# Prompt attention: softmax normalisation moved to GpSimd, PE transposes with a single fp32 value product, double-buffered V, unrolled pair walk

A Trainium2 kernel in raw Bass, reviewed for correctness before it was run.

## The reference

~~~python
import jax, jax.numpy as jnp
from jax import lax
import numpy as np
D_MODEL = 1024
BATCH = 1
SEQ = 1024
DEPTH = 1
DEC_BATCH = 8
DEC_SEQ = 8
PAST_LEN = 2048
PAGE_SIZE = 128
HEAD_DIM = 64
MLA_HEADS = 8
MLA_Q_RANK = 256
MLA_KV_RANK = 128
MLA_NOPE = 64
MLA_ROPE = 32
MLA_V = 64
DIL_HEADS = 8
DIL_PAIRS = ((128, 1), (512, 4), (2048, 16))
MAX_WINDOW = 2048
D_MIX = MLA_HEADS * MLA_V + DIL_HEADS * HEAD_DIM
IN_COLS = MLA_Q_RANK + MLA_KV_RANK + MLA_ROPE + 3 * DIL_HEADS * HEAD_DIM
D_FF = 2816
CONV_W = 3
ROPE_THETA = 10000.0
EPS = 1e-6
Q_BLOCK = 128
NEG = -1e30
MLA_SCALE = (MLA_NOPE + MLA_ROPE) ** -0.5
DIL_SCALE = HEAD_DIM ** -0.5
kernel_name = "hymba_mla_dilated_swa_convffn_step"
def _rmsnorm(x, g):
    xf = x.astype(jnp.float32)
    y = xf * lax.rsqrt(jnp.mean(xf * xf, axis=-1, keepdims=True) + EPS)
    return (y * g.astype(jnp.float32)).astype(x.dtype)
def _rope(x, pos):
    half = x.shape[-1] // 2
    inv = ROPE_THETA ** (-jnp.arange(half, dtype=jnp.float32) / half)
    ang = pos.astype(jnp.float32)[:, None] * inv[None, :]
    cos = jnp.cos(ang)[:, None, :]
    sin = jnp.sin(ang)[:, None, :]
    xf = x.astype(jnp.float32)
    x1, x2 = xf[..., :half], xf[..., half:]
    return jnp.concatenate([x1 * cos - x2 * sin, x2 * cos + x1 * sin], axis=-1).astype(x.dtype)
def _softmax_lse(s):
    m = jnp.max(s, axis=-1, keepdims=True)
    e = jnp.exp(s - m)
    den = jnp.sum(e, axis=-1, keepdims=True)
    return e / den, (m + jnp.log(den))[..., 0]
def _project(xn, pos, w_in, g_q_a, w_q_b, g_kv_a):
    B, S, _ = xn.shape
    z = xn @ w_in
    o1 = MLA_Q_RANK
    o2 = o1 + MLA_KV_RANK
    o3 = o2 + MLA_ROPE
    dw = DIL_HEADS * HEAD_DIM
    cq = _rmsnorm(z[..., :o1], g_q_a)
    q = (cq @ w_q_b).reshape(B, S, MLA_HEADS, MLA_NOPE + MLA_ROPE)
    q_nope = q[..., :MLA_NOPE]
    q_rope = _rope(q[..., MLA_NOPE:], pos)
    ckv = _rmsnorm(z[..., o1:o2], g_kv_a)
    kr = _rope(z[..., o2:o3][:, :, None, :], pos)[:, :, 0, :]
    dq = _rope(z[..., o3:o3 + dw].reshape(B, S, DIL_HEADS, HEAD_DIM), pos)
    dk = _rope(z[..., o3 + dw:o3 + 2 * dw].reshape(B, S, DIL_HEADS, HEAD_DIM), pos)
    dv = z[..., o3 + 2 * dw:].reshape(B, S, DIL_HEADS, HEAD_DIM)
    return q_nope, q_rope, ckv, kr, dq, dk, dv
def _mla_prompt(q_nope, q_rope, ckv, kr, w_uk, w_uv):
    B, S, H, _ = q_nope.shape
    k_nope = jnp.einsum("bsc,chd->bshd", ckv, w_uk.reshape(MLA_KV_RANK, H, MLA_NOPE))
    v = jnp.einsum("bsc,chd->bshd", ckv, w_uv.reshape(MLA_KV_RANK, H, MLA_V))
    nb = S // Q_BLOCK
    qn = q_nope.reshape(B, nb, Q_BLOCK, H, MLA_NOPE).transpose(1, 0, 2, 3, 4)
    qr = q_rope.reshape(B, nb, Q_BLOCK, H, MLA_ROPE).transpose(1, 0, 2, 3, 4)
    kpos = jnp.arange(S)
    def block(args):
        qn_b, qr_b, j = args
        s = (jnp.einsum("bqhd,bkhd->bhqk", qn_b, k_nope)
             + jnp.einsum("bqhr,bkr->bhqk", qr_b, kr)).astype(jnp.float32) * MLA_SCALE
        qpos = j * Q_BLOCK + jnp.arange(Q_BLOCK)
        s = jnp.where(kpos[None, :] <= qpos[:, None], s, NEG)
        p = jax.nn.softmax(s, axis=-1)
        return jnp.einsum("bhqk,bkhd->bqhd", p.astype(v.dtype), v)
    o = lax.map(block, (qn, qr, jnp.arange(nb)))
    return o.transpose(1, 0, 2, 3, 4).reshape(B, S, H * MLA_V)
def _mla_sample(q_nope, q_rope, ckv, kr, cache_ckv, cache_kr, page_table, w_uk, w_uv):
    DB, T, H, _ = q_nope.shape
    past_c = cache_ckv[page_table].reshape(DB, -1, MLA_KV_RANK)
    past_r = cache_kr[page_table].reshape(DB, -1, MLA_ROPE)
    P = past_c.shape[1]
    c_all = jnp.concatenate([past_c, ckv], axis=1)
    r_all = jnp.concatenate([past_r, kr], axis=1)
    q_lat = jnp.einsum("bthd,chd->bthc", q_nope, w_uk.reshape(MLA_KV_RANK, H, MLA_NOPE))
    s = (jnp.einsum("bthc,bsc->bhts", q_lat, c_all)
         + jnp.einsum("bthr,bsr->bhts", q_rope, r_all)).astype(jnp.float32) * MLA_SCALE
    mask = jnp.arange(P + T)[None, :] <= (P + jnp.arange(T))[:, None]
    p = jax.nn.softmax(jnp.where(mask, s, NEG), axis=-1)
    o_lat = jnp.einsum("bhts,bsc->bthc", p.astype(c_all.dtype), c_all)
    o = jnp.einsum("bthc,chd->bthd", o_lat, w_uv.reshape(MLA_KV_RANK, H, MLA_V))
    return o.reshape(DB, T, H * MLA_V)
def _dil_branch_prompt(q, k, v, window, dil):
    B, S, H, Dh = q.shape
    L = S // dil
    blk = window // dil
    nb = -(-L // blk)
    Lp = nb * blk
    N = B * dil
    def sub(a):
        return a.reshape(B, L, dil, H, Dh).transpose(0, 2, 1, 3, 4).reshape(N, L, H, Dh)
    qs = jnp.pad(sub(q), ((0, 0), (0, Lp - L), (0, 0), (0, 0))).reshape(N, nb, blk, H, Dh)
    kp = jnp.pad(sub(k), ((0, 0), (blk, Lp - L), (0, 0), (0, 0))).reshape(N, nb + 1, blk, H, Dh)
    vp = jnp.pad(sub(v), ((0, 0), (blk, Lp - L), (0, 0), (0, 0))).reshape(N, nb + 1, blk, H, Dh)
    kb = jnp.concatenate([kp[:, :-1], kp[:, 1:]], axis=2)
    vb = jnp.concatenate([vp[:, :-1], vp[:, 1:]], axis=2)
    s = jnp.einsum("nbqhd,nbkhd->nbhqk", qs, kb).astype(jnp.float32) * DIL_SCALE
    qi = jnp.arange(blk)[:, None] + blk
    ki = jnp.arange(2 * blk)[None, :]
    dist = qi - ki
    kpos = jnp.arange(nb)[:, None, None] * blk + ki[None] - blk
    valid = (dist >= 0) & (dist <= blk) & (kpos >= 0)
    p, lse = _softmax_lse(jnp.where(valid[None, :, None], s, NEG))
    o = jnp.einsum("nbhqk,nbkhd->nbqhd", p.astype(vb.dtype), vb)
    o = o.reshape(B, dil, Lp, H, Dh)[:, :, :L].transpose(0, 2, 1, 3, 4).reshape(B, S, H, Dh)
    lse = lse.transpose(0, 1, 3, 2).reshape(B, dil, Lp, H)[:, :, :L].transpose(0, 2, 1, 3).reshape(B, S, H)
    return o, lse
def _combine_dil(outs, lses):
    wts = jax.nn.softmax(jnp.stack(lses, axis=0), axis=0)
    o = jnp.einsum("gbsh,gbshd->bshd", wts.astype(outs[0].dtype), jnp.stack(outs, axis=0))
    return o.reshape(o.shape[0], o.shape[1], -1)
def _dil_prompt(q, k, v):
    outs, lses = [], []
    for window, dil in DIL_PAIRS:
        o, lse = _dil_branch_prompt(q, k, v, window, dil)
        outs.append(o)
        lses.append(lse)
    return _combine_dil(outs, lses)
def _dil_sample(q, k, v, win_k, win_v):
    DB, T, H, Dh = q.shape
    Wb = win_k.shape[1]
    k_all = jnp.concatenate([win_k, k], axis=1)
    v_all = jnp.concatenate([win_v, v], axis=1)
    outs, lses = [], []
    for window, dil in DIL_PAIRS:
        nk = window // dil + 1
        idx = Wb + jnp.arange(T)[:, None] - dil * jnp.arange(nk)[None, :]
        valid = idx >= 0
        idx_c = jnp.maximum(idx, 0)
        kg = k_all[:, idx_c]
        vg = v_all[:, idx_c]
        s = jnp.einsum("bthd,btkhd->bthk", q, kg).astype(jnp.float32) * DIL_SCALE
        p, lse = _softmax_lse(jnp.where(valid[None, :, None, :], s, NEG))
        outs.append(jnp.einsum("bthk,btkhd->bthd", p.astype(vg.dtype), vg))
        lses.append(lse)
    return _combine_dil(outs, lses)
def _conv_ffn(xn, conv_state, w_gate, w_up, conv_w, conv_b, w_down):
    T = xn.shape[1]
    g = xn @ w_gate
    u = xn @ w_up
    gp = jnp.concatenate([conv_state, g], axis=1)
    gc = conv_b + sum(conv_w[j] * gp[:, j:j + T] for j in range(CONV_W))
    y = (jax.nn.silu(gc) * u) @ w_down
    return y, gp[:, -(CONV_W - 1):]
def _block(x, pos, conv_state, mla_fn, dil_fn, g_attn, w_in, g_q_a, w_q_b, g_kv_a, w_out,
           g_ffn, w_gate, w_up, conv_w, conv_b, w_down):
    xn = _rmsnorm(x, g_attn)
    q_nope, q_rope, ckv, kr, dq, dk, dv = _project(xn, pos, w_in, g_q_a, w_q_b, g_kv_a)
    o = jnp.concatenate([mla_fn(q_nope, q_rope, ckv, kr), dil_fn(dq, dk, dv)], axis=-1)
    h = x + o @ w_out
    y, conv_new = _conv_ffn(_rmsnorm(h, g_ffn), conv_state, w_gate, w_up, conv_w, conv_b, w_down)
    return h + y, ckv, kr, dk, dv, conv_new
def setup_inputs(seed: int = 0) -> dict:
    key = jax.random.key(seed)
    ks = jax.random.split(key, 32)
    f32 = jnp.float32
    def nrm(k, shape, scale):
        return jax.random.normal(k, shape, f32) * scale
    def gain(k, shape):
        return 1.0 + 0.05 * jax.random.normal(k, shape, f32)
    n_pages = PAST_LEN // PAGE_SIZE
    n_pool = (DEC_BATCH * n_pages * 5) // 4
    w_buf = min(MAX_WINDOW, PAST_LEN)
    page_table = jax.random.permutation(ks[0], n_pool)[:DEC_BATCH * n_pages].reshape(DEC_BATCH, n_pages).astype(jnp.int32)
    return {
        "x_prompt": nrm(ks[1], (BATCH, SEQ, D_MODEL), 1.0),
        "x_sample": nrm(ks[2], (DEC_BATCH, DEC_SEQ, D_MODEL), 1.0),
        "cache_kv_latent": nrm(ks[3], (DEPTH, n_pool, PAGE_SIZE, MLA_KV_RANK), 1.0),
        "cache_k_rope": nrm(ks[4], (DEPTH, n_pool, PAGE_SIZE, MLA_ROPE), 1.0),
        "state_win_k": nrm(ks[5], (DEPTH, DEC_BATCH, w_buf, DIL_HEADS, HEAD_DIM), 1.0),
        "state_win_v": nrm(ks[6], (DEPTH, DEC_BATCH, w_buf, DIL_HEADS, HEAD_DIM), 1.0),
        "state_ffn_conv": nrm(ks[7], (DEPTH, DEC_BATCH, CONV_W - 1, D_FF), 1.0),
        "page_table": page_table,
        "g_attn": gain(ks[8], (DEPTH, D_MODEL)),
        "w_in": nrm(ks[9], (DEPTH, D_MODEL, IN_COLS), D_MODEL ** -0.5),
        "g_q_a": gain(ks[10], (DEPTH, MLA_Q_RANK)),
        "w_q_b": nrm(ks[11], (DEPTH, MLA_Q_RANK, MLA_HEADS * (MLA_NOPE + MLA_ROPE)), MLA_Q_RANK ** -0.5),
        "g_kv_a": gain(ks[12], (DEPTH, MLA_KV_RANK)),
        "w_uk": nrm(ks[13], (DEPTH, MLA_KV_RANK, MLA_HEADS * MLA_NOPE), MLA_KV_RANK ** -0.5),
        "w_uv": nrm(ks[14], (DEPTH, MLA_KV_RANK, MLA_HEADS * MLA_V), MLA_KV_RANK ** -0.5),
        "w_out": nrm(ks[15], (DEPTH, D_MIX, D_MODEL), D_MIX ** -0.5),
        "g_ffn": gain(ks[16], (DEPTH, D_MODEL)),
        "w_gate": nrm(ks[17], (DEPTH, D_MODEL, D_FF), D_MODEL ** -0.5),
        "w_up": nrm(ks[18], (DEPTH, D_MODEL, D_FF), D_MODEL ** -0.5),
        "conv_w": nrm(ks[19], (DEPTH, CONV_W, D_FF), CONV_W ** -0.5),
        "conv_b": nrm(ks[20], (DEPTH, D_FF), 0.01),
        "w_down": nrm(ks[21], (DEPTH, D_FF, D_MODEL), D_FF ** -0.5),
        "g_final": gain(ks[22], (D_MODEL,)),
    }
def reference(x_prompt, x_sample, cache_kv_latent, cache_k_rope, state_win_k, state_win_v, state_ffn_conv,
              page_table, g_attn, w_in, g_q_a, w_q_b, g_kv_a, w_uk, w_uv, w_out, g_ffn, w_gate, w_up,
              conv_w, conv_b, w_down, g_final):
    B, S, _ = x_prompt.shape
    DB, T, _ = x_sample.shape
    past_len = page_table.shape[1] * cache_kv_latent.shape[2]
    w_prompt = min(MAX_WINDOW, S)
    w_buf = state_win_k.shape[2]
    pos_p = jnp.arange(S, dtype=jnp.int32)
    pos_s = past_len + jnp.arange(T, dtype=jnp.int32)
    conv_zero = jnp.zeros((B, CONV_W - 1, D_FF), x_prompt.dtype)
    xp, xs = x_prompt, x_sample
    p_ckv, p_kr, p_wk, p_wv, p_conv = [], [], [], [], []
    s_ckv, s_kr, s_wk, s_wv, s_conv = [], [], [], [], []
    for l in range(DEPTH):
        shared = (g_attn[l], w_in[l], g_q_a[l], w_q_b[l], g_kv_a[l], w_out[l],
                  g_ffn[l], w_gate[l], w_up[l], conv_w[l], conv_b[l], w_down[l])
        xp, ckv, kr, dk, dv, cnew = _block(
            xp, pos_p, conv_zero,
            lambda qn, qr, c, r: _mla_prompt(qn, qr, c, r, w_uk[l], w_uv[l]),
            _dil_prompt, *shared)
        p_ckv.append(ckv)
        p_kr.append(kr)
        p_wk.append(dk[:, -w_prompt:])
        p_wv.append(dv[:, -w_prompt:])
        p_conv.append(cnew)
        xs, ckv, kr, dk, dv, cnew = _block(
            xs, pos_s, state_ffn_conv[l],
            lambda qn, qr, c, r: _mla_sample(qn, qr, c, r, cache_kv_latent[l], cache_k_rope[l], page_table, w_uk[l], w_uv[l]),
            lambda q, k, v: _dil_sample(q, k, v, state_win_k[l], state_win_v[l]),
            *shared)
        s_ckv.append(ckv)
        s_kr.append(kr)
        s_wk.append(jnp.concatenate([state_win_k[l], dk], axis=1)[:, -w_buf:])
        s_wv.append(jnp.concatenate([state_win_v[l], dv], axis=1)[:, -w_buf:])
        s_conv.append(cnew)
    y_prompt = _rmsnorm(xp, g_final)
    y_sample = _rmsnorm(xs, g_final)
    return (y_prompt, y_sample,
            jnp.stack(p_ckv), jnp.stack(p_kr), jnp.stack(p_wk), jnp.stack(p_wv), jnp.stack(p_conv),
            jnp.stack(s_ckv), jnp.stack(s_kr), jnp.stack(s_wk), jnp.stack(s_wv), jnp.stack(s_conv))
_drawn_inputs = setup_inputs
def setup_inputs(seed=0):
    import zlib
    import numpy as np
    out = dict(_drawn_inputs(seed))
    spreads = {}
    factors = {'cache_k_rope': 3.695, 'g_q_a': 8.0, 'conv_b': 8.0}
    for name, (base, spread) in spreads.items():
        noise = np.random.default_rng([zlib.crc32(name.encode()), seed]).standard_normal(out[name].shape)
        drawn = base * np.exp(spread * noise) if base else spread * noise
        out[name] = __import__('jax').numpy.asarray(drawn.astype(out[name].dtype))
    for name, factor in factors.items():
        out[name] = (out[name] * factor).astype(out[name].dtype)
    return out
~~~

## The kernel before

This version passed the check below.

Parts that the change does not touch are left out, as marked.

~~~python
import concourse.bass as bass
from concourse import mybir
from contextlib import ExitStack
import numpy as np
F32 = mybir.dt.float32
F32R = mybir.dt.float32r
I32 = mybir.dt.int32
ALU = mybir.AluOpType
ACT = mybir.ActivationFunctionType
AX = mybir.AxisListType
P = 128
D_MODEL = 1024
SEQ = 1024
DEC_B = 8
DEC_T = 8
PAST = 2048
PAGE = 128
HEADS = 8
HD = 64
Q_RANK = 256
KV_RANK = 128
NOPE = 64
ROPE = 32
QK = NOPE + ROPE
D_FF = 2816
CONV_W = 3
EPS = 1e-6
NEG = -1e30
HUGE = 3e38
MLA_SCALE = QK ** -0.5
DIL_SCALE = HD ** -0.5
DIL_PAIRS = ((128, 1), (512, 4), (2048, 16))
THETA = 10000.0
PT = SEQ // P
NT = PT + 1
NS = DEC_B * DEC_T
TOK = SEQ + NS
KC = D_MODEL // P
HW = HEADS * HD
PAGES = PAST // PAGE
PAIRS = HEADS // 2
FC = D_FF // P
G0 = Q_RANK + KV_RANK + ROPE
GROUPS = ((0, G0), (G0, HW), (G0 + HW, HW), (G0 + 2 * HW, HW))
IN_COLS = G0 + 3 * HW
RD, RM = HD // 2, ROPE // 2
ROT = 3 * RD + 3 * RM
FAR_ROWS = (PAST - 512) // 16
NEAR = 4
WIN_KEYS = DEC_T * FAR_ROWS + 512 + DEC_T
def full(t):
    return t[tuple(slice(None) for _ in t.shape)]
def shape_tables():
    f = np.float32
    pos = np.concatenate([np.arange(SEQ), np.tile(PAST + np.arange(DEC_T), DEC_B)]).astype(f)
# ... lines 56 to 70 left out
    t = np.tile(np.arange(DEC_T), HEADS)[:, None]
# ... lines 72 to 117 left out
def project(nc, sem, io):
    ctx = ExitStack()
    with ctx:
        sb = lambda n, s, d=F32: ctx.enter_context(nc.sbuf_tensor(n, s, d))
        ps = lambda n, s: ctx.enter_context(nc.psum_tensor(n, s, F32))
# ... lines 123 to 154 left out
        S = {n: sem(n) for n in (
# ... lines 156 to 174 left out
        SLOTS = 4
# ... lines 176 to 183 left out
        def _(sp):
# ... lines 185 to 202 left out
            def store(t, ap, dst, ready, done, count=1):
                sp.wait_ge(S[ready], t.n * count + count)
                sp.dma_start(dst, ap).then_inc(S[done], 16)
            def stores(t):
                row = bass.ds(t.n * P, P)
# ... lines 208 to 251 left out
        def _(pool):
            nc.gpsimd.memset(half, -0.5).then_inc(S["p_half"], 1)
            nc.gpsimd.memset(eps, EPS).then_inc(S["p_half"], 1)
            pool.wait_ge(S["p_half"], 2)
            def rows_root(t):
                pool.wait_ge(S["x_ms"], t.n + 1)
                nc.gpsimd.tensor_tensor(xms, xms, eps[:, 0:1], ALU.add).then_inc(S["x_eps"], 1)
                pool.wait_ge(S["x_eps"], t.n + 1)
                nc.gpsimd.tensor_tensor(xrs, xms, half[:, 0:1], ALU.pow).then_inc(S["x_rs"], 1)
            def main(t):
                pool.wait_ge(S["c_ms"], t.n + 1)
                nc.gpsimd.tensor_tensor(cms, cms, eps, ALU.add).then_inc(S["c_eps"], 1)
                pool.wait_ge(S["c_eps"], t.n + 1)
                nc.gpsimd.tensor_tensor(crs, cms, half, ALU.pow).then_inc(S["c_rs"], 1)
                if not ends(t):
                    rows_root(t.after_next())
# ... lines 268 to 338 left out
        def _(dve):
            def weights(a, b):
                for n in range(a, b):
                    dve.wait_ge(S["w_hi"], n + 1)
                    nc.vector.tensor_tensor(flat(loads[n][2], n), slot(n), flat(loads[n][1], n).bitcast(F32),
                                            ALU.subtract).then_inc(S["w_lo"], 1)
            def normalize(t):
                if t.first:
                    dve.wait_ge(S["p_const"], 64)
                dve.wait_ge(S["x_rs"], t.n + 1)
                nc.vector.scalar_tensor_tensor(out=xn[:], in0=x[t.odd][:], scalar=xrs, in1=g_x[:],
                                               op0=ALU.mult, op1=ALU.mult).then_inc(S["xn_ok"], 1)
            def prep(t):
                for i in range(2):
                    dve.wait_ge(S["xT_hi"], t.n * 2 + (i + 1))
                    nc.vector.tensor_tensor(xT_l[t.odd][:, 4 * i:4 * i + 4, :], xp[i][:],
                                            xT_h[t.odd][:, 4 * i:4 * i + 4, :].bitcast(F32),
                                            ALU.subtract).then_inc(S["xT_lo"], 1)
            def rotate(src, out, tmp_a, tmp_b, table, half_n, a_sem, a_n, ok_sem):
                c = table[:, 0:2 * half_n].unsqueeze(1).broadcast_to([P, src.shape[1], 2 * half_n])
                s = table[:, 2 * half_n:3 * half_n].unsqueeze(1).broadcast_to([P, src.shape[1], half_n])
                nc.vector.tensor_tensor(tmp_a, src, c, ALU.mult).then_inc(S[a_sem], 1)
                nc.vector.tensor_tensor(tmp_b[:, :, 0:half_n], src[:, :, half_n:], s, ALU.mult).then_inc(S[a_sem], 1)
                nc.vector.tensor_tensor(tmp_b[:, :, half_n:], src[:, :, 0:half_n], s, ALU.mult).then_inc(S[a_sem], 1)
                dve.wait_ge(S[a_sem], a_n)
                nc.vector.tensor_tensor(out[:, :, 0:half_n], tmp_a[:, :, 0:half_n], tmp_b[:, :, 0:half_n],
                                        ALU.subtract).then_inc(S["sink"], 1)
                nc.vector.tensor_tensor(out[:, :, half_n:], tmp_a[:, :, half_n:], tmp_b[:, :, half_n:],
                                        ALU.add).then_inc(S[ok_sem], 1)
            def main(t):
                heads = lambda ap: ap.rearrange("p (h c) -> p h c", h=HEADS)
                dve.wait_ge(S["c_rs"], t.n + 1)
                nc.vector.scalar_tensor_tensor(out=cn[:, 0:Q_RANK], in0=zp[0][:, 0:Q_RANK], scalar=crs[:, 0:1],
                                               in1=g_c[:, 0:Q_RANK], op0=ALU.mult, op1=ALU.mult).then_inc(S["sink"], 1)
                nc.vector.scalar_tensor_tensor(out=cn[:, Q_RANK:], in0=zp[0][:, Q_RANK:Q_RANK + KV_RANK],
                                               scalar=crs[:, 1:2], in1=g_c[:, Q_RANK:], op0=ALU.mult,
                                               op1=ALU.mult).then_inc(S["cn_ok"], 1)
                if not t.first:
                    dve.wait_ge(S["o_kr"], t.n * 16)
# ... lines 378 to 382 left out
                for i, ok in enumerate(("dq_ok", "dk_ok")):
# ... lines 384 to 392 left out
                    if i == 0:
                        dve.wait_ge(S["cT_hi"], t.n + 1)
                        nc.vector.tensor_tensor(cT_l[:], cp[:, 0:3 * P].rearrange("p (a b) -> p a b", a=3),
                                                cT_h[:].bitcast(F32), ALU.subtract).then_inc(S["cT_lo"], 1)
                if not ends(t):
                    normalize(t.after_next())
# ... lines 399 to 411 left out
        def _(pe):
            def prep(t):
# ... lines 414 to 416 left out
                for i in range(2):
# ... lines 418 to 421 left out
                    last.then_inc(S["xT_ps"], 1)
            def product(out, terms, done):
                n = len(terms) * 3
                i = 0
# ... lines 426 to 429 left out
                if done:
                    last.then_inc(S[done], 1)
            def group(t, g):
                c0, n = GROUPS[g]
# ... lines 434 to 463 left out
                                                  wkv_l[:, c0:c0 + 512])], done)
            staged(pe, prep, main)
def prompt_attention(nc, sem, io):
    ctx = ExitStack()
    with ctx:
        sb = lambda n, s, d=F32: ctx.enter_context(nc.sbuf_tensor(n, s, d))
        ps = lambda n, s: ctx.enter_context(nc.psum_tensor(n, s, F32))
        qn = sb("a_qn", [P, PT, 2 * QK])
        kn = sb("a_kn", [P, PT, 2 * QK])
        vn = sb("a_vn", [P, PT, 2 * HD])
        qh, ql, kh, kl = (sb(n, [P, 2, SEQ], F32R) for n in ("a_qh", "a_ql", "a_kh", "a_kl"))
        vh, vl = (sb(n, [P, PT, 2 * HD], F32R) for n in ("a_vh", "a_vl"))
        ph, pl = (sb(n, [P, PT, 2, P], F32R) for n in ("a_ph", "a_pl"))
        pr = sb("a_pr", [P, 2, 2, SEQ])
        ot = sb("a_ot", [P, SEQ])
        table = [sb("a_causal", [P, SEQ]), sb("a_dilated", [P, SEQ])]
        ident = sb("a_ident", [P, P])
        nm = sb("a_nm", [P, 2, 2])
        den = sb("a_den", [P, 2, 2])
        rden = sb("a_rden", [P, 2, 2])
        diag = sb("a_diag", [P, 2, 2, P])
        sp_ = [ps(f"a_s{h}", [P, SEQ]) for h in range(2)]
        TB = 3
        tp = [ps(f"a_t{i}", [P, 2, 2, P]) for i in range(TB)]
        out_ps = ps("a_o", [P, 2, 2, P])
        op = [out_ps[:, i] for i in range(2)]
        S = {n: sem("a_" + n) for n in (
            "const q_in k_in v_in s_ps neg_go tr_ps tr_hi tr_lo k_lo swap v_hi v_lo neg exp recip norm t_ps t_hi t_lo "
            "o_ps o_half o_ev o_out").split()}
        GROUP = PAIRS * PT
        TR = {0: 8, 1: 4}
        units = [(j + 2) // 2 for j in range(PT)]
        before = [sum(units[:j]) for j in range(PT)]
        UNITS = sum(units)
        assert UNITS % TB == 2
        done_s, done_t = [0, GROUP], [0, PAIRS * UNITS]
        done_tr = [0, PAIRS * TR[0]]
        class At:
            def __init__(self, kind, n, start):
                self.kind, self.n = kind, n
                self.start = start
                self.steps = n * PT + done_s[kind]
                self.units = n * UNITS + done_t[kind]
                self.trs = n * TR[kind] + done_tr[kind]
                self.pair = n + PAIRS * kind
        def walk(eng, prep, steps):
            prep[0](At(0, 0, True))
            prep[1](At(0, 0, True))
            first = True
            for kind in range(2):
                if first:
                    steps(At(0, 0, True), At(0, 1, False))
                    with eng.Fori(1, PAIRS - 1) as n:
                        steps(At(0, n, False), At(0, n + 1, False))
                    steps(At(0, PAIRS - 1, False), At(1, 0, False))
                    first = False
                else:
                    with eng.Fori(0, PAIRS - 1) as n:
                        steps(At(1, n, False), At(1, n + 1, False))
                    steps(At(1, PAIRS - 1, False), None)
        def shapes(kind):
            return (QK, MLA_SCALE) if kind == 0 else (HD, DIL_SCALE)
        def parts(kind, part):
            if kind == 0:
                return [(part, h, f) for h in range(2) for f in range(2)]
            return [(part, 0, f) for f in range(2)]
        block = ctx.enter_context(nc.Block())
        @block.sync
        def _(sp):
            def load(a):
                d = QK if a.kind == 0 else HD
                c = bass.ds(a.n * 2 * d, 2 * d)
                cv = bass.ds(a.n * 2 * HD, 2 * HD)
                rows = lambda ap: ap.rearrange("(j p) c -> p j c", p=P)
                q, k, v = (io["s_q"], io["s_k"], io["s_v"]) if a.kind == 0 else (io["s_dq"], io["p_win_k"], io["p_win_v"])
                if not a.start:
                    sp.wait_ge(S["tr_ps"], a.trs)
                sp.dma_start(qn[:, :, 0:2 * d], rows(q[0:SEQ])[:, :, c]).then_inc(S["q_in"], 16)
                sp.dma_start(kn[:, :, 0:2 * d], rows(k[0:SEQ])[:, :, c]).then_inc(S["k_in"], 16)
                if not a.start:
                    sp.wait_ge(S["v_lo"], a.pair)
                sp.dma_start(vn[:], rows(v[0:SEQ])[:, :, cv]).then_inc(S["v_in"], 16)
            sp.dma_start(ident[:], io["ident"]).then_inc(S["const"], 16)
            sp.dma_start(table[0][:], io["causal"]).then_inc(S["const"], 16)
            sp.dma_start(table[1][:], io["dilated"]).then_inc(S["const"], 16)
            load(At(0, 0, True))
            def steps(a, b):
                if b is not None:
                    load(b)
                sp.wait_ge(S["o_ev"], a.steps + PT)
                sp.dma_start(io["s_o"][bass.ds(a.pair, 1), :, 0:SEQ].rearrange("o p t -> p (o t)"), ot[:])\
                    .then_inc(S["o_out"], 16)
            walk(sp, [lambda a: None] * 2, steps)
            sp.wait_ge(S["o_out"], 16 * 2 * PAIRS)
        @block.gpsimd
        def _(pool):
            def turn(b, done):
                pool.wait_ge(S["v_hi"], b + 1)
                nc.gpsimd.tensor_tensor(vl[:], vn[:], vh[:].bitcast(F32), ALU.subtract).then_inc(S["v_lo"], 1)
                pool.wait_ge(S["s_ps"], done)
                rows = lambda ap, r: ap[bass.ds(b, 1)].rearrange("o s c -> (o s) c")[r, :]
                for src, dst in (("state_win_k", "s_win_k"), ("state_win_v", "s_win_v")):
                    pool.dma_start(rows(io[dst], slice(0, PAST - DEC_T)), rows(io[src], slice(DEC_T, PAST)))\
                        .then_inc(io["moved"], 16)
            turn(0, 2)
            with pool.Fori(1, DEC_B) as b:
                turn(b, b * (2 * PT) + 2)
        @block.scalar
        def _(act):
            def prep(part):
                def run(a):
                    rows = shapes(a.kind)[0]
                    for i, (what, h, f) in enumerate(parts(a.kind, part)):
                        n = part * len(parts(a.kind, part)) + i
                        act.wait_ge(S["tr_ps"], a.trs + (n + 1))
                        bank = sp_[i // 2][:, (i % 2) * 512:(i % 2 + 1) * 512]
                        cols = slice(f * 512, f * 512 + 512)
                        if a.kind == 0:
                            nc.scalar.copy((qh, kh)[what][0:QK, h, cols], bank[0:QK]).then_inc(S["tr_hi"], 1)
                        else:
                            for e in range(2):
                                src = bank[e * HD:(e + 1) * HD]
                                if what == 1:
                                    nc.scalar.copy(kl[HD:P, e, cols], src).then_inc(S["swap"], 1)
                                last = nc.scalar.copy((qh, kh)[what][0:HD, e, cols], src)
                                last.then_inc(S["tr_hi"], 1)
                    if part == 1:
                        act.wait_ge(S["v_in"], a.pair * 16 + 16)
                        if not a.start:
                            act.wait_ge(S["o_ps"], a.steps)
                        nc.scalar.copy(vh[:], vn[:]).then_inc(S["v_hi"], 1)
                return run
            def exp(a, s):
                for h in range(2):
                    act.wait_ge(S["neg"], (a.steps + s) * 2 + (h + 1))
                    w = (s + 1) * P
                    p = pr[:, s % 2, h, 0:w]
                    nc.scalar.activation(p, p, ACT.Exp, bias=nm[:, s % 2, h:h + 1], scale=-1.0,
                                         accum_out=den[:, s % 2, h:h + 1]).then_inc(S["exp"], 1)
            def out(a, s):
                act.wait_ge(S["o_ps"], a.steps + (s + 1))
                if s == 0 and not a.start:
                    act.wait_ge(S["o_out"], a.pair * 16)
                nc.scalar.copy(ot[0:HD, s * P:(s + 1) * P], op[s % 2][0:HD, 0, :]).then_inc(S["o_half"], 1)
                nc.scalar.copy(ot[HD:P, s * P:(s + 1) * P], op[s % 2][HD:P, 1, :]).then_inc(S["o_ev"], 1)
            def high(a, s):
                for u in range(units[s]):
                    k = min(2, s + 1 - 2 * u)
                    act.wait_ge(S["t_ps"], a.units + (before[s] + u + 1))
                    if s == 0 and u == 0 and not a.start:
                        act.wait_ge(S["o_ps"], a.steps)
                    elif u == 0 and s:
                        act.wait_ge(S["o_ps"], a.steps + s)
                    nc.scalar.copy(ph[:, 2 * u:2 * u + k], tp[(before[s] + u) % TB][:, 0:k]).then_inc(S["t_hi"], 1)
            def steps(a, b):
                exp(a, 0)
                exp(a, 1)
                for s in range(PT):
                    if s:
                        out(a, s - 1)
                    high(a, s)
                    if s + 2 < PT:
                        exp(a, s + 2)
# ... lines 627 to 631 left out
        def _(dve):
            dve.wait_ge(S["const"], 48)
            def prep(part):
                def run(a):
                    for i, (what, h, f) in enumerate(parts(a.kind, part)):
# ... lines 637 to 640 left out
                        if a.kind == 0:
                            dve.wait_ge(S["tr_hi"], a.trs + (n + 1))
                            nc.vector.tensor_tensor(lo[0:QK, h, cols], bank[0:QK], hi[0:QK, h, cols].bitcast(F32),
                                                    ALU.subtract).then_inc(S["tr_lo"], 1)
                            continue
                        for e in range(2):
                            dve.wait_ge(S["tr_hi"], (a.n * TR[1] + n) * 2 + (PAIRS * TR[0] + e + 1))
                            nc.vector.tensor_tensor(hi[HD:P, e, cols], bank[e * HD:(e + 1) * HD],
                                                    hi[0:HD, e, cols].bitcast(F32), ALU.subtract)\
                                .then_inc(S[("tr_lo", "k_lo")[what]], 1)
                            if what == 1:
                                dve.wait_ge(S["k_lo"], a.n * 4 + (2 * i + e + 1))
                                nc.vector.tensor_copy(lo[0:HD, e, cols], hi[HD:P, e, cols]).then_inc(S["tr_lo"], 1)
                return run
            def neg(a, s):
                w = (s + 1) * P
                for h in range(2):
                    dve.wait_ge(S["s_ps"], (a.steps + s) * 2 + (h + 1))
                    if s >= 2:
                        dve.wait_ge(S["t_ps"], a.units + before[s - 1])
                    elif not a.start:
                        dve.wait_ge(S["t_ps"], a.units)
                    dve.sem_inc(S["neg_go"])
                    nc.vector.tensor_tensor_reduce(
                        out=pr[:, s % 2, h, 0:w], in0=sp_[h][:, 0:w], in1=table[a.kind][:, SEQ - w:SEQ],
                        scale=-shapes(a.kind)[1], scalar=HUGE, op0=ALU.add, op1=ALU.min,
                        accum_out=nm[:, s % 2, h:h + 1]).then_inc(S["neg"], 1)
            def norm(a, s):
                if s >= 2:
                    dve.wait_ge(S["t_ps"], a.units + before[s - 1])
                elif not a.start:
                    dve.wait_ge(S["t_ps"], a.units)
                dve.wait_ge(S["exp"], (a.steps + s) * 2 + 2)
                nc.vector.reciprocal(rden[:, s % 2, :], den[:, s % 2, :]).then_inc(S["recip"], 1)
                dve.wait_ge(S["recip"], a.steps + (s + 1))
                for h in range(2):
                    nc.vector.tensor_scalar(diag[:, s % 2, h, :], ident[:], rden[:, s % 2, h:h + 1], None, ALU.mult)\
                        .then_inc(S["norm"], 1)
            def low(a, s):
                for u in range(units[s]):
                    k = min(2, s + 1 - 2 * u)
                    dve.wait_ge(S["t_hi"], a.units + (before[s] + u + 1))
                    nc.vector.tensor_tensor(pl[:, 2 * u:2 * u + k], tp[(before[s] + u) % TB][:, 0:k],
                                            ph[:, 2 * u:2 * u + k].bitcast(F32), ALU.subtract).then_inc(S["t_lo"], 1)
            def steps(a, b):
                if a.start:
                    dve.wait_ge(S["const"], 48)
                neg(a, 0)
                neg(a, 1)
                norm(a, 0)
                for s in range(PT):
                    low(a, s)
                    if s + 1 < PT:
                        norm(a, s + 1)
                    if s + 2 < PT:
                        neg(a, s + 2)
                    if s >= PT - 2 and b is not None:
                        prep(s - (PT - 2))(b)
            walk(dve, [prep(0), prep(1)], steps)
        @block.tensor
        def _(pe):
            def prep(part):
                def run(a):
                    if a.start and part == 0:
                        pe.wait_ge(S["const"], 48)
                    pe.wait_ge(S[("q_in", "k_in")[part]], a.pair * 16 + 16)
                    for i, (what, h, f) in enumerate(parts(a.kind, part)):
                        src = (qn, kn)[what]
                        if not (a.start and part == 0):
                            if part == 0:
                                pe.wait_ge(S["neg"], a.steps * 2)
                            else:
                                pe.wait_ge(S["tr_lo"], a.pair * 8 + 4)
                        bank = sp_[i // 2][:, (i % 2) * 512:(i % 2 + 1) * 512]
                        for j in range(4):
# ... lines 716 to 718 left out
                            else:
                                last = nc.tensor.transpose(bank[:, j * P:(j + 1) * P],
                                                           src[:, 4 * f + j, 0:2 * HD], ident[:])
                        last.then_inc(S["tr_ps"], 1)
                return run
            def scores(a, s):
                rows = slice(s * P, (s + 1) * P)
                if s == 0:
                    pe.wait_ge(S["tr_lo"], a.pair * 8 + 8)
                else:
                    pe.wait_ge(S["neg"], (a.steps + s) * 2)
                for h in range(2):
                    for c in range((s + 4) // 4):
# ... lines 732 to 740 left out
                        for i, (x, y) in enumerate(terms):
                            last = nc.tensor.matmul(out, x[r, h, rows], y[r, h, cols], start=(i == 0),
                                                    stop=(i == len(terms) - 1))
                    last.then_inc(S["s_ps"], 1)
            def turn(a, s):
                pe.wait_ge(S["norm"], (a.steps + s) * 2 + 2)
                for u in range(units[s]):
                    k = min(2, s + 1 - 2 * u)
                    g = before[s] + u
                    if g >= TB or not a.start:
                        pe.wait_ge(S["t_lo"], a.units + (g - (TB - 1) if g >= TB else (-1, 0, 0)[g]))
                    for i in range(k):
                        for h in range(2):
                            last = nc.tensor.matmul(tp[(before[s] + u) % TB][:, i, h, :],
                                                    pr[:, s % 2, h, (2 * u + i) * P:(2 * u + i + 1) * P],
                                                    diag[:, s % 2, h, :], start=True, stop=True)
                    last.then_inc(S["t_ps"], 1)
            def value(a, s):
                if s == 0:
                    pe.wait_ge(S["v_lo"], a.pair + 1)
                if s or not a.start:
                    pe.wait_ge(S["o_ev"], a.steps + s)
                for u in range(units[s]):
                    pe.wait_ge(S["t_lo"], a.units + (before[s] + u + 1))
                    for kb in range(2 * u, min(2 * u + 2, s + 1)):
                        for i, (x, y) in enumerate(((vh, ph), (vh, pl), (vl, ph))):
                            last = nc.tensor.matmul(op[s % 2][:], x[:, kb, :], y[:, kb], start=(kb == 0 and i == 0),
                                                    stop=(kb == s and i == 2))
                last.then_inc(S["o_ps"], 1)
            def steps(a, b):
                scores(a, 0)
                scores(a, 1)
                for s in range(PT):
                    turn(a, s)
                    if s + 2 < PT:
                        scores(a, s + 2)
                    if s >= PT - 2 and b is not None:
# ... lines 778 to 780 left out
def sample_latent_attention(nc, sem, io):
    H = PAGES // 4
    ctx = ExitStack()
    with ctx:
        sb = lambda n, s, d=F32: ctx.enter_context(nc.sbuf_tensor(n, s, d))
        ps = lambda n, s: ctx.enter_context(nc.psum_tensor(n, s, F32))
# ... lines 787 to 826 left out
        S = {n: sem("m_" + n) for n in (
# ... lines 828 to 831 left out
        CH = H + 1
        latent = [a.rearrange("p (i b t) -> p b i t", i=PAIRS, b=DEC_B)
                  for a in (op[:, 0:PAIRS * NS], ptp[:, 0:PAIRS].rearrange("p i n -> p (i n)"))]
        def fetch(eng, t, to, cache, done):
            for j in range(PAGES):
                page = eng.value_load(pages[0:1, bass.ds(t.n * PAGES + j, 1)], min_val=0,
                                      max_val=io[cache].shape[0] - 1)
                eng.dma_start(to[t.odd][:, j, :], io[cache][bass.ds(page, 1)].rearrange("o p c -> p (o c)"))\
                    .then_inc(S[f"{done}{t.odd}"], 16)
        mine = lambda ap, e: ap[:].rearrange("p b (i e t) -> p e b i t", i=PAIRS, e=2)[:, e]
        @block.sync
        def _(sp):
            sp.dma_start(pages[:], io["page_table"].unsqueeze(0)).then_inc(S["pages"], 16)
            sp.dma_start(ident[:], io["ident"]).then_inc(S["const"], 16)
            sp.dma_start(fresh[:], io["fresh"]).then_inc(S["const"], 16)
            sp.dma_start(wuk[:], io["w_uk"]).then_inc(S["q_in"], 16)
            sp.dma_start(q[:], io["s_q"][SEQ:TOK, :].rearrange("t (h c) -> t h c", h=HEADS)).then_inc(S["q_in"], 16)
            sp.dma_start(cw[:], io["s_kv_latent"]).then_inc(S["new_in"], 16)
            sp.dma_start(rw[:], io["s_k_rope"]).then_inc(S["new_in"], 16)
# ... lines 851 to 859 left out
            sp.wait_ge(S["fin_ev"], 2)
            sp.dma_start(io["s_o"].rearrange("k p t -> p k t")[:, 0:PAIRS, SEQ:TOK], oT[:]).then_inc(S["stored"], 16)
            sp.wait_ge(S["stored"], 16)
        @block.gpsimd
# ... lines 864 to 872 left out
        def _(act):
            act.wait_ge(S["q_in"], 32)
            nc.scalar.copy(qn[:], q[:, :, 0:NOPE]).then_inc(S["qn_ok"], 1)
            nc.scalar.copy(q3[:, :, 0:ROPE], q[:, :, NOPE:]).then_inc(S["q3_h"], 1)
# ... lines 877 to 894 left out
            def values(t):
                act.wait_ge(S[f"c_in{t.odd}"], t.half * 16 * PAGES + 16 * PAGES)
                if not t.first and not t.second:
                    act.wait_ge(S["o_ps"], t.n - 1)
                nc.scalar.copy(c_h[t.odd][:], c[t.odd][:]).then_inc(S["c_h"], 1)
            def new_rows(t):
                act.wait_ge(S["n_l"], 1)
                if not t.first:
                    act.wait_ge(S["o_ps"], t.n)
                new = lambda ap: ap[:, bass.ds(t.n, 1), :].rearrange("p a n -> p (a n)").bitcast(F32)
                nc.scalar.copy(nb_h[:], new(cn_h)).then_inc(S["nb"], 1)
                nc.scalar.copy(nb_l[:], new(cn_l)).then_inc(S["nb"], 1)
            def prep(t):
                if not t.first:
                    act.wait_ge(S["s_ps"], t.n * CH)
                else:
                    act.wait_ge(S["pre2_h"], 2)
# ... lines 912 to 919 left out
                if not t.first:
                    act.wait_ge(S["tr_ps"], t.n * H)
                nc.scalar.copy(r3[:, :, 0:ROPE], r[t.odd][:]).then_inc(S["r3_h"], 1)
                nc.scalar.copy(r3[:, :, 2 * ROPE:], r[t.odd][:]).then_inc(S["r3_h"], 1)
                for h in range(H):
                    cols = slice(h * 512, h * 512 + 512)
                    act.wait_ge(S["tc_ps"], t.n * H + (h + 1))
                    nc.scalar.copy(cT_h[:, cols].rearrange("p (a b) -> p a b", a=4), tcp[h % 2][:]).then_inc(S["tc_h"], 1)
                    act.wait_ge(S["tr_ps"], t.n * H + (h + 1))
                    nc.scalar.copy(rT[:, cols].rearrange("p (a b) -> p a b", a=4), trp[0:3 * ROPE]).then_inc(S["tr_ev"], 1)
                    if h == 1:
                        values(t)
                if not t.first:
                    high(t.back)
                act.wait_ge(S["min"], t.n + 1)
                nc.scalar.activation(pr[t.odd][:], pr[t.odd][:], ACT.Exp, bias=st[:, t.odd, 5:6], scale=-1.0,
                                     accum_out=st[:, t.odd, 6:7]).then_inc(S["exp"], 1)
            def high(t):
                act.wait_ge(S["pt_ps"], t.n * 2 + 1)
                if not t.first:
                    act.wait_ge(S["o_ps"], t.n)
                nc.scalar.copy(pT_h[:, 0:8], ptp[:, 0:8]).then_inc(S["pt_h"], 1)
                act.wait_ge(S["pt_ps"], t.n * 2 + 2)
# ... lines 943 to 945 left out
            def main(t):
                if t.last:
                    high(t)
                act.wait_ge(S["o_ps"], t.n + 1)
                b = bass.ds(t.n * DEC_T, DEC_T)
                nc.scalar.copy(ol_h[:, :, b], op[:, 0:NS].rearrange("p (h t) -> p h t", h=HEADS)).then_inc(S["o_h"], 1)
            staged(act, prep, main, DEC_B)
            act.wait_ge(S["fin_ps"], 1)
            o = scp[0][:].rearrange("p (i e n) -> p i e n", i=PAIRS, e=2)
            nc.scalar.copy(oT[0:HD], o[0:HD, :, 0]).then_inc(S["fin_ev"], 1)
            nc.scalar.copy(oT[HD:P], o[HD:P, :, 1]).then_inc(S["fin_ev"], 1)
        @block.vector
        def _(dve):
            dve.wait_ge(S["const"], 32)
            nc.vector.memset(zero[:], 0.0).then_inc(S["zeros"], 1)
            for a in (qb_h, qb_l, qrb):
# ... lines 962 to 979 left out
            def prep(t):
# ... lines 981 to 996 left out
                neg(t, CH - 1)
                dve.wait_ge(S["neg"], t.n * CH + CH)
                nc.vector.tensor_reduce(st[:, t.odd, 5:6], st[:, t.odd, 0:5], AX.X, ALU.min).then_inc(S["min"], 1)
            def neg(t, h):
                w = 512 if h < H else DEC_T
                dve.wait_ge(S["s_ps"], t.n * CH + (h + 1))
                if h == 0 and not t.first and not t.second:
                    dve.wait_ge(S["pt_ps"], t.n * 2 - 2)
                dve.sem_inc(S["neg_go"])
                nc.vector.tensor_tensor_reduce(
                    out=pr[t.odd][:, h * 512:h * 512 + w], in0=scp[h % 2][0:NS, 0:w],
                    in1=zero[:] if h < H else fresh[:], scale=-MLA_SCALE, scalar=HUGE, op0=ALU.add, op1=ALU.min,
                    accum_out=st[:, t.odd, h:h + 1]).then_inc(S["neg"], 1)
            def split(t):
                dve.wait_ge(S["c_h"], t.n + 1)
                sub(c_l[t.odd][:], c[t.odd][:], c_h[t.odd][:]).then_inc(S["c_l"], 1)
            def norm(t):
                dve.wait_ge(S["exp"], t.n + 1)
                nc.vector.reciprocal(st[:, t.odd, 7:8], st[:, t.odd, 6:7]).then_inc(S["recip"], 1)
                dve.wait_ge(S["recip"], t.n + 1)
                nc.vector.tensor_scalar(pr[t.odd][:], pr[t.odd][:], st[:, t.odd, 7:8], None, ALU.mult)\
                    .then_inc(S["norm"], 1)
            def low(t):
                dve.wait_ge(S["pt_h"], t.n * 3 + 1)
                sub(pT_l[:, 0:8], ptp[:, 0:8], pT_h[:, 0:8]).then_inc(S["pt_l"], 1)
# ... lines 1022 to 1139 left out
def sample_window_attention(nc, sem, io):
    FAR = 4 * FAR_ROWS
    UNIT = (FAR, FAR + DEC_T, 512)
    AT = (0, FAR, 2 * FAR + DEC_T)
    N = 3 * PAIRS
    FLIP, HIGH = 6, 8
    STEP = P + 2 * DEC_T
    ctx = ExitStack()
    with ctx:
        sb = lambda n, s, d=F32: ctx.enter_context(nc.sbuf_tensor(n, s, d))
        ps = lambda n, s: ctx.enter_context(nc.psum_tensor(n, s, F32))
# ... lines 1151 to 1177 left out
        S = {n: sem("w_" + n) for n in (
# ... lines 1179 to 1423 left out
def output_projection(nc, sem, io):
    acc, hT_h, hT_l = io["acc"], io["hT_h"], io["hT_l"]
    ctx = ExitStack()
    with ctx:
        sb = lambda n, s, d=F32: ctx.enter_context(nc.sbuf_tensor(n, s, d))
        ps = lambda n, s: ctx.enter_context(nc.psum_tensor(n, s, F32))
# ... lines 1430 to 1442 left out
        S = {n: sem("o_" + n) for n in (
# ... lines 1444 to 1564 left out
def gated_mlp(nc, sem, io):
    acc, hT_h, hT_l = io["acc"], io["hT_h"], io["hT_l"]
    PAD = NT * P
    COEF = DEC_B * (CONV_W - 1) + CONV_W + 1
    LASTS = (DEC_B + 1) * (CONV_W - 1)
    ITER = FC // 2
    MAIN = 832
    REST, SAMPLE = TOK - MAIN, SEQ - MAIN
    ctx = ExitStack()
    with ctx:
        sb = lambda n, s, d=F32: ctx.enter_context(nc.sbuf_tensor(n, s, d))
        ps = lambda n, s: ctx.enter_context(nc.psum_tensor(n, s, F32))
# ... lines 1577 to 1598 left out
        S = {n: sem("f_" + n) for n in (
            "const rows g_in u_in d_in g_hi u_hi d_hi g_lo u_lo d_lo g_ps u_ps d_ps coef_ps coef copied gx_ok tap1 conv "
            "conv_s1 conv_s silu mul_s mul a_hi a_lo d_add pad c_half ms eps rs y_ok out out0 out1 last_ps last_ev sink").split()}
        DT = NT * 2
# ... lines 1603 to 1875 left out
PHASES = (project, prompt_attention, sample_latent_attention, sample_window_attention,
          output_projection, gated_mlp)
def hybrid_decoder_step(nc, io):
    with ExitStack() as ctx:
        io = {**io, "moved": ctx.enter_context(nc.semaphore("moved")), "moves": 16 * 2 * DEC_B}
        for phase in PHASES:
            if phase is output_projection:
                io["acc"] = ctx.enter_context(nc.sbuf_tensor("acc", [P, NT, D_MODEL], F32))
                for n in ("hT_h", "hT_l"):
                    io[n] = ctx.enter_context(nc.sbuf_tensor(n, [P, KC, TOK], F32R))
            with ExitStack() as own:
                used = []
                def sem(name):
                    used.append(own.enter_context(nc.semaphore(name)))
# ... lines 1890 to 1894 left out
_OUTS = [
# ... lines 1896 to 1903 left out
_VIEWS = {
# ... lines 1905 to 1920 left out
_SCRATCH = {
# ... lines 1922 to 1924 left out
def kernel(**inputs):
# ... lines 1926 to 1931 left out
    for name, a in {**inputs, **shape_tables()}.items():
        a = _np.ascontiguousarray(a)
        arrays[f"in_{name}"] = a
        ap = nc.dram_tensor(f"in_{name}", a.shape, _mybir.dt.from_np(a.dtype), kind="ExternalInput").ap()
        io[name] = ap.rearrange(_VIEWS[name]) if name in _VIEWS else ap
    for name, shape in _OUTS:
        ap = nc.dram_tensor(f"out_{name}", shape, F32, kind="ExternalOutput").ap()
        io[name] = ap.rearrange(_VIEWS[name])
    for name, shape in _SCRATCH.items():
        io[name] = nc.dram_tensor(f"scratch_{name}", shape, F32, kind="Internal").ap()
# ... lines 1942 to 1945 left out
~~~

## The change

The change takes work off the vector engine in prompt attention. GpSimd scales the exponentials in place by the reciprocal row sums, the tensor engine transposes them against the identity, and one fp32 product with V replaces the three split float32r products. V gets two buffers with one semaphore each, so a pair's V can load while the previous pair is still in use. The walk over pairs is fully unrolled, and the window-cache copies are issued once per pair from the GpSimd queue.

~~~diff
--- before.py
+++ after.py
@@ -469,27 +469,25 @@
         sb = lambda n, s, d=F32: ctx.enter_context(nc.sbuf_tensor(n, s, d))
         ps = lambda n, s: ctx.enter_context(nc.psum_tensor(n, s, F32))
         qn = sb("a_qn", [P, PT, 2 * QK])
         kn = sb("a_kn", [P, PT, 2 * QK])
-        vn = sb("a_vn", [P, PT, 2 * HD])
+        vn = [sb(f"a_vn{i}", [P, PT, 2 * HD]) for i in range(2)]
         qh, ql, kh, kl = (sb(n, [P, 2, SEQ], F32R) for n in ("a_qh", "a_ql", "a_kh", "a_kl"))
-        vh, vl = (sb(n, [P, PT, 2 * HD], F32R) for n in ("a_vh", "a_vl"))
-        ph, pl = (sb(n, [P, PT, 2, P], F32R) for n in ("a_ph", "a_pl"))
+        pt = sb("a_pt", [P, PT, 2, P])
         pr = sb("a_pr", [P, 2, 2, SEQ])
         ot = sb("a_ot", [P, SEQ])
         table = [sb("a_causal", [P, SEQ]), sb("a_dilated", [P, SEQ])]
         ident = sb("a_ident", [P, P])
         nm = sb("a_nm", [P, 2, 2])
         den = sb("a_den", [P, 2, 2])
         rden = sb("a_rden", [P, 2, 2])
-        diag = sb("a_diag", [P, 2, 2, P])
         sp_ = [ps(f"a_s{h}", [P, SEQ]) for h in range(2)]
         TB = 3
         tp = [ps(f"a_t{i}", [P, 2, 2, P]) for i in range(TB)]
         out_ps = ps("a_o", [P, 2, 2, P])
         op = [out_ps[:, i] for i in range(2)]
         S = {n: sem("a_" + n) for n in (
-            "const q_in k_in v_in s_ps neg_go tr_ps tr_hi tr_lo k_lo swap v_hi v_lo neg exp recip norm t_ps t_hi t_lo "
+            "const q_in k_in v_in0 v_in1 s_ps neg_go tr_ps tr_hi tr_lo k_lo swap v_hi v_lo neg exp recip norm t_ps t_hi t_lo "
             "o_ps o_half o_ev o_out").split()}
         GROUP = PAIRS * PT
         TR = {0: 8, 1: 4}
         units = [(j + 2) // 2 for j in range(PT)]
@@ -508,20 +506,11 @@
                 self.pair = n + PAIRS * kind
         def walk(eng, prep, steps):
             prep[0](At(0, 0, True))
             prep[1](At(0, 0, True))
-            first = True
-            for kind in range(2):
-                if first:
-                    steps(At(0, 0, True), At(0, 1, False))
-                    with eng.Fori(1, PAIRS - 1) as n:
-                        steps(At(0, n, False), At(0, n + 1, False))
-                    steps(At(0, PAIRS - 1, False), At(1, 0, False))
-                    first = False
-                else:
-                    with eng.Fori(0, PAIRS - 1) as n:
-                        steps(At(1, n, False), At(1, n + 1, False))
-                    steps(At(1, PAIRS - 1, False), None)
+            pairs = [At(kind, n, kind == 0 and n == 0) for kind in range(2) for n in range(PAIRS)]
+            for a, b in zip(pairs, pairs[1:] + [None]):
+                steps(a, b)
         def shapes(kind):
             return (QK, MLA_SCALE) if kind == 0 else (HD, DIL_SCALE)
         def parts(kind, part):
             if kind == 0:
@@ -539,11 +528,11 @@
                 if not a.start:
                     sp.wait_ge(S["tr_ps"], a.trs)
                 sp.dma_start(qn[:, :, 0:2 * d], rows(q[0:SEQ])[:, :, c]).then_inc(S["q_in"], 16)
                 sp.dma_start(kn[:, :, 0:2 * d], rows(k[0:SEQ])[:, :, c]).then_inc(S["k_in"], 16)
-                if not a.start:
-                    sp.wait_ge(S["v_lo"], a.pair)
-                sp.dma_start(vn[:], rows(v[0:SEQ])[:, :, cv]).then_inc(S["v_in"], 16)
+                if a.pair >= 2:
+                    sp.wait_ge(S["o_ps"], a.steps - PT)
+                sp.dma_start(vn[a.pair % 2][:], rows(v[0:SEQ])[:, :, cv]).then_inc(S[f"v_in{a.pair % 2}"], 16)
             sp.dma_start(ident[:], io["ident"]).then_inc(S["const"], 16)
             sp.dma_start(table[0][:], io["causal"]).then_inc(S["const"], 16)
             sp.dma_start(table[1][:], io["dilated"]).then_inc(S["const"], 16)
             load(At(0, 0, True))
@@ -556,19 +545,21 @@
             walk(sp, [lambda a: None] * 2, steps)
             sp.wait_ge(S["o_out"], 16 * 2 * PAIRS)
         @block.gpsimd
         def _(pool):
-            def turn(b, done):
-                pool.wait_ge(S["v_hi"], b + 1)
-                nc.gpsimd.tensor_tensor(vl[:], vn[:], vh[:].bitcast(F32), ALU.subtract).then_inc(S["v_lo"], 1)
-                pool.wait_ge(S["s_ps"], done)
-                rows = lambda ap, r: ap[bass.ds(b, 1)].rearrange("o s c -> (o s) c")[r, :]
+            def norm(a, s):
+                pool.wait_ge(S["recip"], a.steps + (s + 1))
+                w = (s + 1) * P
+                for h in range(2):
+                    p = pr[:, s % 2, h, 0:w]
+                    nc.gpsimd.tensor_scalar(p, p, rden[:, s % 2, h:h + 1], 1.0, ALU.mult, ALU.mult).then_inc(S["norm"], 1)
+            def steps(a, b):
                 for src, dst in (("state_win_k", "s_win_k"), ("state_win_v", "s_win_v")):
-                    pool.dma_start(rows(io[dst], slice(0, PAST - DEC_T)), rows(io[src], slice(DEC_T, PAST)))\
+                    pool.dma_start(io[dst][a.pair, 0:PAST - DEC_T, :], io[src][a.pair, DEC_T:PAST, :])\
                         .then_inc(io["moved"], 16)
-            turn(0, 2)
-            with pool.Fori(1, DEC_B) as b:
-                turn(b, b * (2 * PT) + 2)
+                for s in range(PT):
+                    norm(a, s)
+            walk(pool, [lambda a: None] * 2, steps)
         @block.scalar
         def _(act):
             def prep(part):
                 def run(a):
@@ -586,13 +577,8 @@
                                 if what == 1:
                                     nc.scalar.copy(kl[HD:P, e, cols], src).then_inc(S["swap"], 1)
                                 last = nc.scalar.copy((qh, kh)[what][0:HD, e, cols], src)
                                 last.then_inc(S["tr_hi"], 1)
-                    if part == 1:
-                        act.wait_ge(S["v_in"], a.pair * 16 + 16)
-                        if not a.start:
-                            act.wait_ge(S["o_ps"], a.steps)
-                        nc.scalar.copy(vh[:], vn[:]).then_inc(S["v_hi"], 1)
                 return run
             def exp(a, s):
                 for h in range(2):
                     act.wait_ge(S["neg"], (a.steps + s) * 2 + (h + 1))
@@ -613,9 +599,9 @@
                     if s == 0 and u == 0 and not a.start:
                         act.wait_ge(S["o_ps"], a.steps)
                     elif u == 0 and s:
                         act.wait_ge(S["o_ps"], a.steps + s)
-                    nc.scalar.copy(ph[:, 2 * u:2 * u + k], tp[(before[s] + u) % TB][:, 0:k]).then_inc(S["t_hi"], 1)
+                    nc.scalar.copy(pt[:, 2 * u:2 * u + k], tp[(before[s] + u) % TB][:, 0:k]).then_inc(S["t_hi"], 1)
             def steps(a, b):
                 exp(a, 0)
                 exp(a, 1)
                 for s in range(PT):
@@ -664,35 +650,20 @@
                     nc.vector.tensor_tensor_reduce(
                         out=pr[:, s % 2, h, 0:w], in0=sp_[h][:, 0:w], in1=table[a.kind][:, SEQ - w:SEQ],
                         scale=-shapes(a.kind)[1], scalar=HUGE, op0=ALU.add, op1=ALU.min,
                         accum_out=nm[:, s % 2, h:h + 1]).then_inc(S["neg"], 1)
-            def norm(a, s):
-                if s >= 2:
-                    dve.wait_ge(S["t_ps"], a.units + before[s - 1])
-                elif not a.start:
-                    dve.wait_ge(S["t_ps"], a.units)
+            def over(a, s):
                 dve.wait_ge(S["exp"], (a.steps + s) * 2 + 2)
                 nc.vector.reciprocal(rden[:, s % 2, :], den[:, s % 2, :]).then_inc(S["recip"], 1)
-                dve.wait_ge(S["recip"], a.steps + (s + 1))
-                for h in range(2):
-                    nc.vector.tensor_scalar(diag[:, s % 2, h, :], ident[:], rden[:, s % 2, h:h + 1], None, ALU.mult)\
-                        .then_inc(S["norm"], 1)
-            def low(a, s):
-                for u in range(units[s]):
-                    k = min(2, s + 1 - 2 * u)
-                    dve.wait_ge(S["t_hi"], a.units + (before[s] + u + 1))
-                    nc.vector.tensor_tensor(pl[:, 2 * u:2 * u + k], tp[(before[s] + u) % TB][:, 0:k],
-                                            ph[:, 2 * u:2 * u + k].bitcast(F32), ALU.subtract).then_inc(S["t_lo"], 1)
             def steps(a, b):
                 if a.start:
                     dve.wait_ge(S["const"], 48)
                 neg(a, 0)
                 neg(a, 1)
-                norm(a, 0)
+                over(a, 0)
                 for s in range(PT):
-                    low(a, s)
                     if s + 1 < PT:
-                        norm(a, s + 1)
+                        over(a, s + 1)
                     if s + 2 < PT:
                         neg(a, s + 2)
                     if s >= PT - 2 and b is not None:
                         prep(s - (PT - 2))(b)
@@ -747,26 +718,25 @@
                 for u in range(units[s]):
                     k = min(2, s + 1 - 2 * u)
                     g = before[s] + u
                     if g >= TB or not a.start:
-                        pe.wait_ge(S["t_lo"], a.units + (g - (TB - 1) if g >= TB else (-1, 0, 0)[g]))
+                        pe.wait_ge(S["t_hi"], a.units + (g - (TB - 1) if g >= TB else (-1, 0, 0)[g]))
                     for i in range(k):
                         for h in range(2):
-                            last = nc.tensor.matmul(tp[(before[s] + u) % TB][:, i, h, :],
-                                                    pr[:, s % 2, h, (2 * u + i) * P:(2 * u + i + 1) * P],
-                                                    diag[:, s % 2, h, :], start=True, stop=True)
+                            last = nc.tensor.transpose(tp[(before[s] + u) % TB][:, i, h, :],
+                                                       pr[:, s % 2, h, (2 * u + i) * P:(2 * u + i + 1) * P],
+                                                       ident[:])
                     last.then_inc(S["t_ps"], 1)
             def value(a, s):
                 if s == 0:
-                    pe.wait_ge(S["v_lo"], a.pair + 1)
+                    pe.wait_ge(S[f"v_in{a.pair % 2}"], a.pair // 2 * 16 + 16)
                 if s or not a.start:
                     pe.wait_ge(S["o_ev"], a.steps + s)
                 for u in range(units[s]):
-                    pe.wait_ge(S["t_lo"], a.units + (before[s] + u + 1))
+                    pe.wait_ge(S["t_hi"], a.units + (before[s] + u + 1))
                     for kb in range(2 * u, min(2 * u + 2, s + 1)):
-                        for i, (x, y) in enumerate(((vh, ph), (vh, pl), (vl, ph))):
-                            last = nc.tensor.matmul(op[s % 2][:], x[:, kb, :], y[:, kb], start=(kb == 0 and i == 0),
-                                                    stop=(kb == s and i == 2))
+                        last = nc.tensor.matmul(op[s % 2][:], vn[a.pair % 2][:, kb, :], pt[:, kb], start=(kb == 0),
+                                                stop=(kb == s))
                 last.then_inc(S["o_ps"], 1)
             def steps(a, b):
                 scores(a, 0)
                 scores(a, 1)
~~~

## The check

The check is the build for the chip, then a run in the instruction-level simulator with its race detector on. The run must end, and the outputs must be finite and agree with the reference within bounds. The ways it can end:

A. it passes
B. a data race: two accesses to the same memory (SBUF, PSUM or DRAM) that nothing orders, a PSUM bank conflict among them
C. a semaphore race: a wait that different increments can meet, or an increment or clear that is not ordered with a wait and can change what the wait sees
D. deadlock or hang: instructions wait on each other for ever, whether the build finds the cycle, the simulator stops, or the run times out
E. NaN or inf turns up in an output or on the way
F. wrong values: finite, but they differ from the reference by more than the check allows
G. a read of memory that was never written or still holds another tile's data, or an access out of bounds
H. the build refuses the kernel: no space, an operand or instruction that the hardware rules do not allow, or a check of the builder such as low-precision accumulation
I. the chip stops the program with an error

## The review, before the run

Notation: pair `p` runs 0..7, with `a.steps = 8p`, `a.units = 20p`, and units per step 1,1,2,2,3,3,4,4.

**`pr` (highest risk, four engines in place).** DVE `neg(s)` writes, ACT `exp(s)` rewrites, Pool `norm(s)` rewrites, PE `turn(s)` reads.
- Pool waits only on `recip >= a.steps + (s + 1)`. The reciprocal itself follows `dve.wait_ge(S["exp"], (a.steps + s) * 2 + 2)`, so both heads' exponentials are done.
- PE waits for `norm` at `(a.steps + s) * 2 + 2`, and Pool gives two increments per step.
- Reuse: `neg(s)` for s >= 2 waits for `t_ps >= a.units + before[s - 1]`, which is exactly the end of `turn(s-2)`. At a pair change it waits for all of `a.units`. Closed.

**`rden`, `den`, `nm`.** The DVE self-wait on `recip` is gone, but DVE no longer reads `rden`. Overwriting `rden[s%2]` at s+2 follows `exp(s+2)`, `neg(s+2)`, `turn(s)` and `norm(s)`, so Pool's read is over. The same chain runs back through `recip(s)`, which protects `den` and `nm`.

**`tp` (3 banks).** The only reader is now ACT, so `t_hi` is the right release.
- For g >= 3 the wait is `a.units + g - 2`, which is the copy of unit g-3.
- Across pairs 20 % 3 = 2. Bank 0 was last used by unit 18 and needs `a.units - 1`. Bank 1 was last used by unit 19 and needs `a.units`. Bank 2 needs less than it waits for. The tuple `(-1, 0, 0)` fits.

**`pt`.** The first unit of `high(s)` waits `o_ps >= a.steps + s`, so `value(s-1)` has finished reading. `value(s)` waits for `t_hi` unit by unit.

**`vn[2]`.** The load of pair p waits `o_ps >= a.steps - PT` = 8(p-1), the end of pair p-2, which used the same buffer. PE waits `a.pair // 2 * 16 + 16`, giving 16, 32, 48, 64 on each semaphore. The next DMA on a semaphore is issued only after PE has passed the earlier wait, so no partial counts mix.

**`out_ps`.** `value(s)` waits for `o_ev` of the previous step, so the single bank is never written while ACT reads it.

**Deadlock.** The tightest loop is `turn(7)`. Its unit 19 needs `t_hi` of unit 16, whose copy needs `value(6)`. The `t_lo` wait before the change already imposed this, because `low` followed `high`, and the PE loop order is unchanged.
- DVE issues `over(s+1)` before `neg(s+2)`. `exp(s+1)` itself waits only for `neg(s+1)`, which precedes it.
- `over(7)` precedes `prep(0)(b)`, so `turn(7)` can proceed.
- SP's V wait for pair p is already implied by its `o_ev` wait for pair p-2.
- Removing ACT's V split also removes its `o_ps` wait in `prep(1)`. No other buffer there relied on it, since Q/K writes follow `tr_ps`.

**Window copies.** Eight pairs times two DMAs times 16 is 256, equal to `moves`. Rows 0..2039 of batch `a.pair` are the same ranges as before, and only the pacing differs. Every `At` is now built from Python integers, so the slices are static.

**Shapes and rules.** `vn[..][:, kb, :]` is [128,128] and `pt[:, kb]` is [128,2,128], so the output is 256 columns in one bank. fp32 transposes against `ident` are already used in `prep`, and PE has waited on `const`. Pool touches only SBUF (`pr`, `rden`), as the Trainium skill's PSUM page requires. PSUM stays at 4+3+1 = 8 banks. SBUF shrinks. `v_hi`, `v_lo` and `t_lo` are idle but harmless.

**Reads of unwritten data.** Normalisation covers `(s+1)*P` columns and the transposes read exactly those blocks. `k` limits the odd last block in both the transpose and the copy.

**Numerics.** The result is `exp * (1/den)` in fp32, then an fp32 product, which should be at least as accurate as the split form.

**Least trusted place.** `nc.gpsimd.tensor_scalar(p, p, rden[...], 1.0, ALU.mult, ALU.mult)` mixes a pointer scalar with an immediate on Pool, a form not visible elsewhere in the shown code. Nothing in the notes forbids it.

Chances: A 90%, B 3%, C 1%, D 2%, E 0.5%, F 1%, G 0.5%, H 1.5%, I 0.5%.

Forecast: A

## The result

The version passed the check. It also gave the right result on a Trainium2 chip.

## Why

The version passed the check and gave the right result on a chip. No run with a part left out is shown, so the reasons below are read from the code.

**`pr`, written by DVE, rewritten in place by ACT and Pool, then read by PE.** DVE writes scores in `neg`, ACT overwrites them in `exp`, Pool scales them and PE transposes them. Each hand-over has a count.
- ACT waits on `neg` per head.
- DVE's `over` waits for both heads with `dve.wait_ge(S["exp"], (a.steps + s) * 2 + 2)`.
- Pool waits with `pool.wait_ge(S["recip"], a.steps + (s + 1))`, and PE with `pe.wait_ge(S["norm"], (a.steps + s) * 2 + 2)`.

The return path has no direct edge from Pool to DVE. It runs through PE: `neg` waits for `t_ps >= a.units + before[s - 1]`, the end of `turn(s-2)`, and that turn waited for both `norm` increments. The same chain protects `rden` and `den`. A PE wait one lower on `norm` would let it transpose head 1 while Pool was still scaling it.

**`tp`, three PSUM tensors.** The DVE reader is gone, so the release moved from `t_lo` to `t_hi`. Unit g waits for `g - 2` copies within its pair, which means units 0 to g-3 are out, and g-3 is the previous user of the same tensor. At a pair change 20 % 3 is 2, so units 18 and 19 last used tensors 0 and 1, and the tuple `(-1, 0, 0)` covers both. Had either PE wait stayed on `t_lo`, nothing in the changed attention code would have raised it, and PE would have stopped. A count one lower would let PE write a bank that ACT is reading, at least at units 15 and 19, whose previous user lies in the same step.

**`vn`, now two buffers with a semaphore each.** Pair 1's V load waits only for `tr_ps`, so pair 0's V may still be in flight when it is issued. With one `v_in` semaphore, pair 1's early increments could have helped meet pair 0's wait. The DMA page of the Trainium skill warns of this and asks for one semaphore per in-flight slot.

With `v_in0` and `v_in1`, a semaphore's next DMA is issued only after `sp.wait_ge(S["o_ps"], a.steps - PT)`. That is 8(p-1) for pair p, the end of pair p-2, whose V was waited for before its products. The same wait keeps the load from overwriting V that PE still reads.

**`pt`.** ACT's first copy of step s waits for `o_ps` at `a.steps + s`, after `value(s-1)` has read. `value(s)` then waits for `t_hi` unit by unit.

**The removed `o_ps` wait in ACT's `prep`.** It stood in front of the copy into `vh`, which no longer exists. The writes of `qh` and `kh` follow `tr_ps`. PE issues those transposes after `pe.wait_ge(S["neg"], a.steps * 2)`, when every score product of the earlier pair has been read.

**Window copies.** Eight pairs times two DMAs times 16 gives 256, which equals `"moves": 16 * 2 * DEC_B`. The total depends on the number of DMAs issued; one pair skipped would have left any wait for `moves` short.

**Numbers.** A full fp32 product replaces three split products, and the scaling moves from the diagonal matmul to an fp32 multiply. The check shows the error is within bounds. It does not show how large the error is, nor whether it is smaller than before. Whether the kernel is faster is not shown either. Several PE and ACT lines are left out, among them the call of `value`; the diff does not touch them.

## On a chip

A simulator pass leaves open the chip's own timing and its fp32 matmul and GpSimd arithmetic; here the run on a Trainium2 chip gave the right result. The semaphore chains traced above order the accesses they cover under any timing, but nothing shown tells how many chip runs were made or what the margins were.

## The review in hindsight

The forecast of a pass was right. The deciding steps were the counted ones: for `tp`, "For g >= 3 the wait is `a.units + g - 2`, which is the copy of unit g-3", together with 20 % 3 = 2 for the pair change; and for `pr`, that `before[s - 1]` is "exactly the end of `turn(s-2)`", which also closes the Pool-to-DVE edge that has no semaphore of its own.

The place it trusted least, the GpSimd `tensor_scalar` with a pointer scalar and an immediate, built and computed correctly.

Two steps were brief. "No other buffer there relied on it, since Q/K writes follow `tr_ps`" is right but does not say why: those transposes come on PE after the earlier pair's score products, and PE also waits for `neg` at `a.steps * 2` before them. And "should be at least as accurate as the split form" was asserted without a figure; the result shows agreement within the bounds, not that ranking.

## What to carry to other kernels

When one reader of a shared buffer is removed, move every release wait that counted it to the readers that remain, and count the reuse again across the outer-loop boundary, where the ring's remainder shifts the slots. When an engine joins an in-place chain, check that the next writer's wait passes through that engine's increments, even if only by way of a third engine. When a load becomes double-buffered, give each buffer its own DMA semaphore, since two loads in flight on one semaphore can meet a wait early.
